# A change to a kernel

A Trainium2 kernel in raw Bass. Each change is traced through the code before it is run; then its result is given, and at the end why.

## The inputs

From the reference program:

~~~python
D_MODEL = 1024
BATCH = 1
SEQ = 512
DEPTH = 1
CHUNK = 64
MIX_WIDTH = D_MODEL
CONV_W = MIX_WIDTH // 2
LRU_W = MIX_WIDTH - CONV_W
N_CONV_HEADS = 8
N_LRU_HEADS = 8
CONV_HD = CONV_W // N_CONV_HEADS
LRU_HD = LRU_W // N_LRU_HEADS
SHORT_CONV_K = 3
LRU_CONV_K = 4
LRU_C = 8.0
N_IN = 3 * CONV_W + 2 * LRU_W
PEER_HEADS = 8
PEER_TOPK = 16
N_KEYS = 128
N_EXPERTS = N_KEYS * N_KEYS
PEER_DK = 128
PEER_DK_HALF = PEER_DK // 2
PEER_BLOCK = 128
EPS = 1e-6
Q_BLOCK = 128
A_HEADS = 8
A_HEAD_DIM = 64
A_WIDTH = A_HEADS * A_HEAD_DIM
B_HEADS = 8
B_Q_RANK = 256
B_KV_RANK = 128
B_NOPE = 64
B_ROPE = 32
B_V_DIM = 64
B_WIDTH = B_HEADS * B_V_DIM
ROPE_BASE = 10000.0
FFN_HIDDEN = 2816
NORM_EPS = 1e-6
NEG_INF = -1e30
IN_SIZES = (A_WIDTH, A_WIDTH, A_WIDTH, A_HEADS, B_Q_RANK, B_KV_RANK, B_ROPE, D_MODEL, D_MODEL)
IN_WIDTH = 3 * A_WIDTH + A_HEADS + B_Q_RANK + B_KV_RANK + B_ROPE + 2 * D_MODEL
_drawn_inputs = setup_inputs
def setup_inputs(seed=0):
    out = dict(first_inputs(seed))
    for name, value in second_inputs(seed + 1).items():
        if name != "x":
            out[name + "_2"] = value
    return out
def setup_inputs(seed=0):
    import zlib
    import numpy as np
    out = dict(_drawn_inputs(seed))
    spreads = {}
    factors = {'norm1_g': 4.772,
     'conv_b_b': 2.77,
     'b_r': 8.0,
     'b_i': 8.0,
     'gn_a': 8.0,
     'gn_b': 8.0,
     'norm2_g': 6.252,
     'norm_mix_g_2': 3.368,
     'q_a_norm_g_2': 8.0,
     'kv_a_norm_g_2': 8.0,
     'b_gate_2': 8.0,
     'norm_ffn_g_2': 6.956}
    for name, (base, spread) in spreads.items():
        noise = np.random.default_rng([zlib.crc32(name.encode()), seed]).standard_normal(out[name].shape)
        drawn = base * np.exp(spread * noise) if base else spread * noise
        out[name] = __import__('jax').numpy.asarray(drawn.astype(out[name].dtype))
    for name, factor in factors.items():
        out[name] = (out[name] * factor).astype(out[name].dtype)
    return out
~~~

## The kernel

This version passes the check below. Parts that the changes do not touch are left out, as marked.

~~~python
import math
from contextlib import ExitStack
import numpy as np
import concourse.bass as bass
from concourse import mybir
F32 = mybir.dt.float32
F32R = mybir.dt.float32r
I32 = mybir.dt.int32
U32 = mybir.dt.uint32
ALU = mybir.AluOpType
ACT = mybir.ActivationFunctionType
AX_X = mybir.AxisListType.X
P = 128
T = 512
D = 1024
KD = D // P
TB = T // P
# ... lines 18 to 20 left out
HEADS = 8
HEAD_DIM = 64
LRU_C = 8.0
TOPK = 16
# ... lines 25 to 36 stand in the diff
NOPE = 64
FFN_TILES = 22
# ... lines 39 to 43 left out
SPLIT = 3
# ... lines 45 to 47 left out
ROWS_AT = 256
TOGETHER = 2
HEAD_SUMS = 16
# ... lines 51 to 62 left out
CONST_AT = {}
# ... lines 64 to 68 left out
def two_pi_parts(scale, bits, n):
    rest, parts = 2 * math.pi * scale, []
    for _ in range(n):
        unit = 2.0 ** (math.floor(math.log2(rest)) + 1 - bits)
        part = math.floor(rest / unit) * unit
# ... lines 74 to 79 left out
    def inc(self, key):
        self.count += self.step
        if self.counting:
            assert key not in self.values, key
            self.values[key] = self.count
        assert self.values[key] == self.count, key
        return self.sem, self.step
# ... lines 87 to 89 left out
        return key in self.values
# ... lines 91 to 94 left out
class Banks:
    def __init__(self, tensors):
        self.tensors, self.order, self.at = tensors, [], {}
    def take(self, key):
        self.at[key] = len(self.order) % len(self.tensors)
        self.order.append(key)
        return self.tensors[self.at[key]]
# ... lines 102 to 125 left out
MIX_ORDER = list(range(KEPT, N_GROUPS)) + list(range(KEPT))
PLAN = weight_plan()
BLOCK_AT = {name: n for n, name in enumerate(PLAN)}
# ... lines 129 to 141 left out
def build(nc, a, out_cols, values, counting):
    with ExitStack() as ctx:
        def sb(name, shape, dt=F32, scope=ctx):
            return scope.enter_context(nc.sbuf_tensor(name, shape, dt))
        def sem(name):
            return ctx.enter_context(nc.semaphore(name))
        def signal(name, step=1):
            return Signal(sem(name), step, values.setdefault(name, {}), counting)
# ... lines 150 to 160 left out
        columns_landed = signal("columns_landed", 16)
        consts_landed = signal("consts_landed", 16)
# ... lines 163 to 169 stand in the diff
        weight_landed = [signal(f"weight{i}_landed", 16) for i in range(2)]
        position_landed = signal("position_landed", 16)
# ... lines 172 to 182 left out
        banks = Banks([ctx.enter_context(nc.psum_tensor(f"bank{i}", [P, T], F32)) for i in range(N_BANKS)])
# ... lines 184 to 186 left out
        scope = ExitStack()
        x = sb("residual", [P, KD, T], F32, scope)
        scope.close()
        scope = ExitStack()
# ... lines 191 to 193 left out
        scope = ExitStack()
        latent_kv_hi = sb("latent_kv_hi", [P, T], F32R, scope)
        latent_kv_lo = sb("latent_kv_lo", [P, T], F32R, scope)
# ... lines 197 to 209 stand in the diff
        table = sb("rotation_table", [P, T])
# ... lines 211 to 213 left out
        scope = ExitStack()
# ... lines 215 to 227 left out
        u_fac = sb("u_fac", [P, 4, T], F32, scope)
# ... lines 229 to 234 stand in the diff
        decay, minus_decay = lam_t[:, 3, :], lam_t[:, 4, :]
# ... lines 236 to 238 left out
        y_hi = [h_hi[:, c, :] for c in range(4)] + [lru_hi[:, c, :] for c in range(4)]
# ... lines 240 to 246 stand in the diff
        sums16 = sb("sums", [P, 4, TOPK, TOPK], F32, route)
        best = sb("best", [P, HEADS, TOPK], F32, route)
# ... lines 249 to 251 left out
        chosen = sb("chosen", [P, 3, HEADS * TOPK], F32, route)
# ... lines 253 to 259 left out
        scores = sb("scores", [P, TB, HEADS, 2, N_KEYS], F32, route)
        column_at = half_at[:].rearrange("p c h s -> p c (h s)")
# ... lines 262 to 282 stand in the diff
        att = ExitStack()
        h_scale = sb("h_scale", [P, T], F32, att)
# ... lines 285 to 290 stand in the diff
        final_rstd = sb("final_rstd", [P, T], F32, att)
        stats = sb("att_stats", [P, 64, 3], F32, att)
        k_rot = sb("k_rot", [P, T], F32R, att)
        cosine = sb("cosine", [P, T], F32, att)
        scope = ExitStack()
# ... lines 296 to 298 left out
        scope = ExitStack()
# ... lines 300 to 302 left out
        scope = ExitStack()
# ... lines 304 to 309 left out
        scope = ExitStack()
# ... lines 311 to 346 left out
        scope = ExitStack()
# ... lines 348 to 352 left out
        def const(name):
            lo, hi = CONST_AT[name]
            return consts[:, lo:hi]
        def col(name, i=0):
            c = COLUMN_AT[name] + i
            return columns[:, c:c + 1]
# ... lines 359 to 364 left out
        ADA_ROWS = {0: 0, 1: 1, 3: 2, 4: 3, 8: 4, 9: 5, 11: 6, 12: 7}
# ... lines 366 to 374 left out
        def ada_done(j):
            return pe["ada", j] if j in ADA_ROWS else dve["ada", j]
        PAIR = {}
# ... lines 378 to 383 stand in the diff
        def held_bank(k):
            return banks["held", k] if k < N_BANKS else stat_bank
# ... lines 386 to 405 left out
        for tb in range(1, TB):
            step = 2 if tb == TB - 1 else 1
            ROUTED_AT.append([ROUTED_AT[-1][-1] + 1 + step * n for n in range(ROUTE_STEPS)])
        TURNED_AT = {ROUTED_AT[tb][-1] + 1: tb for tb in range(SCATTERED, TB)}
# ... lines 410 to 418 stand in the diff
            t0 = 4 * quad + 2 * half
            return stage[(tb * P + t0) // TOK % 2][:, :, :, t0 % TOK:t0 % TOK + 2].rearrange("p g j t -> p (g j) t")
        def placed_part(tb, quad, half, part):
            return banks["place", tb, quad, half][:].rearrange("p (t h n) -> p h n t", t=2, h=2)[:, part]
        def tensor():
            M = nc.tensor
            def take(key):
                bank = banks.take(key)
                before = banks.before(key)
                for done in (act, dve):
# ... lines 429 to 454 stand in the diff
                return M.matmul(bank, w_l, m_h, start=False, stop=stop)
            def sums(key, tiles, at, groups=False, blocks=range(TB)):
# ... lines 457 to 470 left out
            h_hi_tiles, h_lo_tiles = tiles_of(h_hi), tiles_of(h_lo)
# ... lines 472 to 482 left out
            def shift_columns(half):
                M.wait_ge(*act["ada_row", half])
                for q in range(4):
                    at = ROWS_AT + 4 * half + q
# ... lines 487 to 489 left out
            rows = sorted(ADA_ROWS)
# ... lines 491 to 493 left out
            row = [take(("ada_row", half)) for half in range(2)]
# ... lines 495 to 505 left out
            ready = h_ready("h1")
# ... lines 507 to 613 left out
            for h in range(HEADS + 1):
                if 2 <= h < HEADS:
                    product(("q", h), BLOCK_AT["w_q", h], h_hi_tiles, h_lo_tiles)
                if h:
# ... lines 618 to 620 left out
                    for c in range(2):
                        bank = take(("score", h - 1, c))
                        for tb in range(TB):
                            ins = M.matmul(bank[:, tb * N_KEYS:(tb + 1) * N_KEYS],
                                           q_tile[64 * c:64 * c + 64, (h - 1) % 2, tb * P:(tb + 1) * P],
# ... lines 626 to 632 stand in the diff
                for n in range(3):
                    ins = M.transpose(bank[:, n * P:(n + 1) * P], chosen[:, n, :], const("ident"))
# ... lines 635 to 645 left out
            for j in range(AHEAD * GROUP):
                if j in TURNED_AT:
# ... lines 648 to 653 stand in the diff
                    for n in range(GROUP):
                        hidden_product((g + 1) * GROUP + n)
                m_hi, m_lo = mixed[PAIR[g]]
# ... lines 657 to 668 stand in the diff
                if s == 0:
                    M.wait_ge(*pool["x2_added", 0, 6])
# ... lines 671 to 685 left out
            def queries(n):
# ... lines 687 to 690 left out
                for key in names:
                    take(key)
                    at = key[1] if n == 0 else key[1] + (2 if key[0] == "q_swap" else 0)
# ... lines 694 to 741 left out
            def gate_part(n, half):
                b = BLOCK_AT["w_gates2", n]
                hi, lo = w_hi[b % SPLIT], w_lo[b % SPLIT]
# ... lines 745 to 794 left out
            def att_values(head_no):
# ... lines 796 to 802 left out
                for kb in range(TB):
                    blocks = slice(4 * kb, 3 * kb + TB)
                    hi, lo = v_hi[kind][:, kb, pair], v_lo[kind][:, kb, pair]
# ... lines 806 to 809 left out
            def branch(name, k, first):
                side = 4 if first else 0
                product((name, k), BLOCK_AT["w_" + name, k // 2], tiles_of(att_hi[:, side:side + 4], 4),
                        tiles_of(att_lo[:, side:side + 4], 4), (lambda tile: att_split(side + tile)) if k == 0 else None,
                        order=range(4), at=k % 2 * 512)
# ... lines 815 to 861 left out
            for m in range(KD - 1):
                bank = take(("down", m))
                for c in range(3):
                    n = BLOCK_AT["w_ffn_down", m, c]
                    width = block_width(n) // P
# ... lines 867 to 904 left out
        def scalar():
# ... lines 906 to 925 left out
            def root(key, at, n, width):
                S.activation(rms[:, at:at + n], stat_bank[:, at:at + n], ACT.Sqrt, bias=col("eps"),
                             scale=1.0 / width).then_inc(*act.inc(key))
# ... lines 929 to 994 left out
            def head_squares(tiles):
# ... lines 996 to 1006 left out
                at = HEAD_SUMS + 8 * tiles[0]
                S.wait_ge(*pe["head_sum", tiles[-1]])
                root(("head_root", tiles[0]), at, 8 * len(tiles), HEAD_DIM)
            def head_expand(tiles):
                for c in tiles:
                    at = HEAD_SUMS + 8 * c
# ... lines 1013 to 1075 left out
            for h in range(HEADS + 1):
                if h < HEADS:
# ... lines 1078 to 1083 left out
                    S.activation(q_tile[:, h % 2, :], banks["q", h][:], ACT.Copy).then_inc(*act.inc(("q", h)))
                if h:
                    for c in range(2):
                        S.wait_ge(*pe["score", h - 1, c])
                        S.activation(scores[:, :, h - 1, c, :], banks["score", h - 1, c][:].rearrange("p (t n) -> p t n", t=TB),
                                     ACT.Copy).then_inc(*act.inc(("score", h - 1, c)))
            def hidden_gelu(j):
# ... lines 1091 to 1095 left out
                if g > KEPT + 1 and n == 0:
                    S.wait_ge(*dve["mix_lo", g - 2, GROUP - 1])
                if g == KEPT + 1 and n in (0, HALF):
# ... lines 1099 to 1105 stand in the diff
                S.activation(w, w, ACT.Exp).then_inc(*act.inc(("softened", tb)))
            def turned(tb):
                S.wait_ge(*pe["turn", tb])
                if tb >= SCATTERED + 2:
                    S.wait_ge(*dve["hot", tb - 2, QUADS - 1])
                S.activation(route_hi[tb % 2][:], banks["turn", tb][:, 2 * P:3 * P], ACT.Copy).then_inc(*act.inc(("route_hi", tb)))
                S.activation(chosen_t[tb % 2][:].rearrange("p n t -> p (n t)"), banks["turn", tb][:, 0:3 * P], ACT.Copy) \
                    .then_inc(*act.inc(("turn", tb)))
            def placed(tb, quad):
                t0 = 4 * quad
                at, s = t0 % TOK, (tb * P + t0) // TOK
                if at == 0 and s >= SCATTERED * (P // TOK) + 2:
                    S.wait_ge(*stage_stored[s % 2][s - 2])
# ... lines 1119 to 1124 left out
            for j in range(AHEAD * GROUP):
                for tb in range(TB):
                    if ROUTED_AT[tb][-2] == j:
                        soften(tb)
                if j in TURNED_AT:
# ... lines 1130 to 1138 stand in the diff
                g = MIX_ORDER[i]
                S.wait_ge(*dve["mixed", g, n])
# ... lines 1141 to 1149 stand in the diff
                        mix_hi(i, n)
                        hidden_gelu((g + 1) * GROUP + n)
                for k in range(KD):
# ... lines 1153 to 1158 stand in the diff
                    if i == len(MIX_ORDER) - 1:
                        S.wait_ge(*dve["x2", g, k])
                        if k == 0:
                            S.wait_ge(*pe["v", MIX_ORDER[i - 1], KD - 1])
                        S.activation(h_hi[:, k, :], x[:, k, :], ACT.Copy, scale=gain_mix[:, k:k + 1]) \
                            .then_inc(*act.inc(("h3_hi", k)))
                        for s in range(2):
                            first = k == 0
                            if k > 1:
                                S.wait_ge(*pool["x2_added", s, k - 1])
                            S.activation(scaled[:, s, :] if first else square[:, s, :], x[:, k, :], ACT.Square,
                                         scale=col("final", k) if s else 1.0).then_inc(*act.inc(("x2_square", s, k)))
# ... lines 1171 to 1177 left out
            S.activation(r_new, r_new, ACT.Sqrt, bias=col("eps"), scale=1.0 / D).then_inc(*act.inc("x2_new"))
# ... lines 1179 to 1248 left out
            def exponent(u):
# ... lines 1250 to 1254 left out
                S.activation(prob[u % 4][:, 0:n], banks["att", u][:, 0:n], ACT.Exp, bias=stats[:, u, 0:1],
                             accum_out=stats[:, u, 1:2]).then_inc(*act.inc(("att", u)))
# ... lines 1257 to 1356 left out
        def vector():
# ... lines 1358 to 1369 left out
            def chain(ins, key=None):
                steps[0] += 1
                ins.then_inc(*dve.inc(key or ("step", steps[0])))
                V.wait_ge(*dve.now())
# ... lines 1374 to 1398 left out
            def low(key, dst, tmp, hi, shift=None):
                if shift is None:
                    V.tensor_tensor(dst, tmp, hi.bitcast(F32), ALU.subtract).then_inc(*dve.inc(key))
                else:
                    V.scalar_tensor_tensor(dst, tmp, shift, hi.bitcast(F32), ALU.add, ALU.subtract).then_inc(*dve.inc(key))
# ... lines 1404 to 1548 left out
            def add_to_x(k, product, key, gate=None, done=None):
                V.wait_ge(*pe[done or product])
                if gate is None:
                    V.tensor_tensor(x[:, k, :], banks[product][:], x[:, k, :], ALU.add).then_inc(*dve.inc(product))
                else:
                    V.scalar_tensor_tensor(x[:, k, :], banks[product][:], gate, x[:, k, :], ALU.mult, ALU.add) \
                        .then_inc(*dve.inc(product))
                dve.also(key, product)
# ... lines 1557 to 1616 left out
            def route_tokens(tb):
# ... lines 1618 to 1651 left out
                if tb < SCATTERED:
                    chain(V.tensor_copy(column_u, chosen[:, 1, :]))
                    chain(V.tensor_scalar(column_at[:, 0, :], column_u, 3, None, ALU.logical_shift_right))
# ... lines 1655 to 1667 stand in the diff
                if quad == 0:
                    V.wait_ge(*act["turn", tb])
# ... lines 1670 to 1672 left out
                elif tb > SCATTERED:
                    V.wait_ge(*pe["place", tb - 1, QUADS - N_HOT + quad])
# ... lines 1675 to 1678 left out
                for t in range(4):
                    for part, w in enumerate((route_hi[tb % 2][:].bitcast(F32), route_lo[tb % 2][:])):
                        steps[0] += 1
                        V.tensor_scalar(weights[:, t, part, :], const("iota"), placed[:, 1, t0 + t:t0 + t + 1],
                                        w[:, t0 + t:t0 + t + 1], ALU.is_equal, ALU.mult) \
                            .then_inc(*dve.inc(("hot", tb, quad) if (t, part) == (3, 1) else ("step", steps[0])))
            def placed_quad(tb, quad):
                for half in range(2):
# ... lines 1687 to 1692 stand in the diff
                next(routers[0])
            ada_columns(40, 48, 0.0, "gate2")
            for j in range(AHEAD * GROUP):
# ... lines 1696 to 1698 left out
                for tb, quad in QUADS_AT.get(j, ()):
                    make_hot(tb, quad)
                    if (tb, quad) in QUAD_BEFORE:
                        placed_quad(*QUAD_BEFORE[tb, quad])
                split_lo(BLOCK_AT["expert_u", j] + 2)
            placed_quad(*LAST_QUAD)
            late = []
            def finish_mix():
                if late:
# ... lines 1708 to 1714 stand in the diff
                g = MIX_ORDER[i]
                v = hidden[g % 2][:, n, :].rearrange("p (s t) -> p s t", t=TOK)
# ... lines 1717 to 1720 left out
                if g >= KEPT:
                    V.wait_ge(*act["u", g * GROUP + n])
                V.tensor_tensor(v, v, weight[g % 2][:, :, n, :], ALU.mult).then_inc(*dve.inc(("mixed", g, n)))
# ... lines 1724 to 1727 left out
            def table_steps():
# ... lines 1729 to 1732 left out
                for scale, parts in ((256.0, two_pi_parts(256.0, 10, 5)), (1.0, two_pi_parts(1.0, 14, 2))):
                    yield chain(V.tensor_scalar(turns[:], table[:], 1.0 / (2 * math.pi * scale), rounder, ALU.mult, ALU.add))
                    yield chain(V.tensor_scalar(turns[:], turns[:], -rounder, None, ALU.add))
                    for part in parts:
                        yield chain(V.scalar_tensor_tensor(table[:], turns[:], -part, table[:], ALU.mult, ALU.add))
                yield chain(V.tensor_scalar(table[:], table[:], col("phase"), None, ALU.add))
# ... lines 1739 to 1744 stand in the diff
                    for n in range(GROUP):
                        mix_tile(i, n)
                        split_lo(BLOCK_AT["expert_u", (g + 1) * GROUP + n] + 2)
                for k in range(KD):
                    split_lo(BLOCK_AT["expert_v", g * KD + k] + 2)
# ... lines 1750 to 1756 stand in the diff
                            .then_inc(*dve.inc(("x2", g, k)))
# ... lines 1758 to 1763 stand in the diff
                                               ALU.mult, ALU.subtract).then_inc(*dve.inc(("h3_lo", k)))
# ... lines 1765 to 1899 left out
                V.tensor_reduce(stats[:, u, 0:1], banks["att", u][:, 0:n], AX_X, ALU.max, negate=True) \
# ... lines 1901 to 2027 left out
        def gpsimd():
            G = nc.gpsimd
# ... lines 2030 to 2048 left out
            G.memset(zeros[:], 0.0).then_inc(*pool.inc("zeros"))
            split_lo(1)
            G.memset(padded[:, :, 0:3], 0.0).then_inc(*pool.inc("pad"))
            for i in range(8):
                split_lo(i + 2)
            G.memset(conv_pad[:, :, 0:2], 0.0).then_inc(*pool.inc("conv_pad"))
            for i in range(8, 18):
                split_lo(i + 2)
            def head_lo(c):
                G.wait_ge(*act["y_hi", c])
                G.tensor_tensor(y_lo[c], temporary(c), y_hi[c].bitcast(F32), ALU.subtract).then_inc(*pool.inc(("y_lo", c)))
# ... lines 2060 to 2068 left out
                if k < KD - 1:
                    x_adds("x1", k, act["x1_square", k])
# ... lines 2071 to 2090 stand in the diff
                    if i >= 2:
                        G.wait_ge(*dve["mix_lo", MIX_ORDER[i - 2], GROUP - 1])
                    G.dma_start(weight[g % 2][:].rearrange("p s j t -> p (s j t)"),
                                coefs[g].rearrange("p s j t -> p (s j t)")).then_inc(*weight_landed[g % 2].inc(g))
                    if g < KEPT:
                        G.wait_ge(*hidden_stored[g % 2][g, HALF])
                        G.dma_start(hidden[g % 2][:], hidden_store[g]).then_inc(*hidden_landed[g % 2].inc(g))
# ... lines 2098 to 2105 stand in the diff
                    if k:
                        G.wait_ge(*act["x2_square", s, k])
                        if k > 1:
                            G.wait_ge(*pool["x2_added", s, k - 1])
# ... lines 2110 to 2113 left out
            for u, (kind, h, i) in enumerate(UNITS):
                p = prob[u % 4][:, 0:(i + 1) * P]
                G.wait_ge(*dve["att_sum", u])
                G.tensor_scalar(p, p, stats[:, u, 2:3], None, ALU.mult).then_inc(*pool.inc(("att_prob", u)))
# ... lines 2118 to 2123 left out
            for f in range(FFN_TILES):
                G.wait_ge(*act["silu", f])
                if f == 0:
                    G.wait_ge(*act["ffn_scale"])
# ... lines 2128 to 2130 left out
        def sync():
# ... lines 2132 to 2189 left out
            Y.wait_ge(*dve["gain2"])
# ... lines 2191 to 2202 left out
            def store_stage(tb, quad):
                s = (tb * P + 4 * quad) // TOK
                Y.wait_ge(*dve["place", tb, quad, 1])
                Y.dma_start(coefs[:, :, s, :, :].rearrange("g p j t -> p g (j t)"),
                            stage[s % 2][:].rearrange("p g j t -> p g (j t)")).then_inc(*stage_stored[s % 2].inc(s))
            for j in range(AHEAD * GROUP):
                for here in QUADS_AT.get(j, ()):
                    if here in QUAD_BEFORE:
                        tb, quad = QUAD_BEFORE[here]
                        if 4 * quad % TOK == TOK - 4:
                            store_stage(tb, quad)
                load_weights(BLOCK_AT["expert_u", j] + 5)
                save_hidden(j)
                store_zeros()
            store_stage(*LAST_QUAD)
            save_hidden(AHEAD * GROUP)
            last = MIX_ORDER[-1]
            for k in range(KD):
                load_weights(BLOCK_AT["expert_v", last * KD + k] + 5)
                Y.wait_ge(*dve["x2", last, k])
# ... lines 2223 to 2233 left out
            def keys_twice(kind):
                for part in range(2):
                    Y.dma_start(key_hi[lo_rows(part), part::2, :].bitcast(F32), key_hi[hi_rows(part), part::2, :].bitcast(F32)) \
                        .then_inc(*k_twice[part].inc(kind))
# ... lines 2238 to 2301 left out
def lay_out(i):
    f32 = np.float32
    half = ROPE // 2
    row = np.arange(P)
    inv = (10000.0 ** (-np.arange(half, dtype=np.float64) / half)).astype(f32)
    is_cos = (row >= 64) & (row < 96)
    first = (row % 32) < half
# ... lines 2309 to 2362 left out
    out["w_out2"] = in_tiles(i["w_out_2"][0])
# ... lines 2364 to 2369 stand in the diff
    import concourse.bacc as bacc
# ... lines 2371 to 2380 left out
    got = np.asarray(r.results[0]["out_cols"])
    return np.ascontiguousarray(got.transpose(1, 0, 2).reshape(1, D, T).transpose(0, 2, 1))
~~~

## The check

Each version is built for the chip and then run in the instruction-level simulator with its race detector on. The run must end, and the outputs must be finite and agree with the reference within bounds. A version can fail by a data race, a semaphore race, a deadlock, NaN or inf, wrong values, a read of memory that it has not written, or a refusal by the build. The simulator fills memory that was never written with NaN and refuses most reads of bytes that still belong to an earlier tile.

## Change 1, to the kernel above

~~~diff
--- before.py
+++ after.py
@@ -25,12 +25,15 @@
 N_KEYS = 128
 GROUP = 8
 N_GROUPS = N_KEYS // GROUP
-AHEAD = 14
+AHEAD = 15
 KEPT = AHEAD - 1
 HALF = GROUP // 2
 N_HOT = 2
 TOK = 16
 QUADS = P // 4
+PICKED = 64
+DT = T - PICKED
+ROWS = 4
 SCATTERED = 2
 ROUTE_STEPS = HEADS + HEADS // 2 + 4 + 2
 ROPE = 32
@@ -163,7 +166,8 @@
         gate_w_landed = signal("gate_w_landed", 16)
         keys_landed = signal("keys_landed", 16)
         zeros_stored = [signal(f"zeros{tb}_stored", 16) for tb in range(SCATTERED)]
-        scattered = signal("scattered", 16)
+        scattered = [signal(f"scattered{tb}", 16) for tb in range(SCATTERED)]
+        rows_landed = [signal(f"rows{i}_landed", 16) for i in range(ROWS)]
         stage_stored = [signal(f"stage{i}_stored", 16) for i in range(2)]
         hidden_stored = [signal(f"hidden{i}_stored", 16) for i in range(2)]
         hidden_landed = [signal(f"hidden{i}_landed", 16) for i in range(2)]
@@ -197,13 +201,13 @@
         scope.close()
         v_b_lo = sb("v_b_lo", [P, TB, 512], F32R)
         ada = sb("ada", [P, 48])
-        gain2 = sb("gain2", [P, KD])
         ada_sum = sb("ada_sum", [P, 48])
         h_hi = sb("h_hi", [P, KD, T], F32R)
         h_lo = sb("h_lo", [P, KD, T], F32R)
         square = sb("square", [P, 2, T])
         scaled = sb("scaled", [P, 2, T])
         rms = sb("rms", [P, 96])
+        gain2 = sb("gain2", [P, KD])
         zeros = sb("zeros", [P, P])
         gain_mix = sb("gain_mix", [P, KD])
         gate_bias = sb("gate_bias", [P, 16])
@@ -229,6 +233,7 @@
         conv_pad = sb("conv_pad", [P, 2, T + 2], F32, scope)
         gate_c = sb("gate_c", [P, 2, T], F32, scope)
         a_square = sb("a_square", [P, T], F32, scope)
+        sb("lru_spacer", [P, HEADS], F32, scope)
         lru_hi = sb("lru_hi", [P, 4, T], F32R, scope)
         lru_lo = sb("lru_lo", [P, 4, T], F32R, scope)
         expanded = [a_square, sb("expanded", [P, T], F32, scope)]
@@ -240,7 +245,12 @@
         y_lo = [h_lo[:, c, :] for c in range(4)] + [lru_lo[:, c, :] for c in range(4)]
         scope.close()
         scope = ExitStack()
-        hidden = [sb(f"hidden{i}", [P, GROUP, T], F32, scope) for i in range(2)]
+        hidden = [sb(f"hidden{i}", [P, GROUP, DT], F32, scope) for i in range(2)]
+        own_x = sb("own_x", [P, D], F32, scope)
+        row_at = sb("row_at", [P, PICKED], U32, scope)
+        row_share = sb("row_share", [P, PICKED], F32, scope)
+        row_coef = sb("row_coef", [P, PICKED], F32, scope)
+        fold = sb("fold", [P, PICKED], F32, scope)
         route = ExitStack()
         top_s = sb("top_s", [P, HEADS, 2, TOPK], F32, route)
         top_i = sb("top_i", [P, HEADS, 2, TOPK], U32, route)
@@ -262,21 +272,24 @@
         column_f = half_f[:].rearrange("p c h s -> p c (h s)")
         place_f = sums16[:, 0].rearrange("p a b -> p (a b)")[:, 0:HEADS * TOPK]
         column_u = sums16[:, 1].rearrange("p a b -> p (a b)")[:, 0:HEADS * TOPK].bitcast(U32)
-        place_at = sb("place_at", [P, SCATTERED, HEADS * TOPK], U32, route)
-        share = sb("share", [P, SCATTERED, HEADS * TOPK], F32, route)
+        place_at = square[:, 0, 0:SCATTERED * HEADS * TOPK].rearrange("p (b c) -> p b c", b=SCATTERED).bitcast(U32)
+        share = square[:, 1, 0:SCATTERED * HEADS * TOPK].rearrange("p (b c) -> p b c", b=SCATTERED)
         q_tile = scaled
         keys = stage[1][:].rearrange("p g j t -> p (g j t)")[:, 0:HEADS * N_KEYS].rearrange("p (h n) -> p h n", h=HEADS)
         route.close()
-        weight = [sb(f"weight{i}", [P, T // TOK, GROUP, TOK], F32, scope) for i in range(2)]
+        weight = [sb(f"weight{i}", [P, DT // TOK, GROUP, TOK], F32, scope) for i in range(2)]
         mixed_hi = sb("mixed_hi", [P, GROUP, T], F32R, scope)
         mixed_lo = sb("mixed_lo", [P, GROUP, T], F32R, scope)
         mixed = [(mixed_hi, mixed_lo), (h_hi, h_lo)]
         position = sb("position", [P, T], I32, scope)
         turns = sb("turns", [P, T], F32, scope)
+        own_sum = sb("own_sum", [P, D], F32, scope)
+        rows = [sb(f"rows{i}", [P, D], F32, scope)[:] for i in range(2)] \
+            + [t[:].rearrange("p k t -> p (k t)") for t in (square, scaled)]
         scope.close()
-        hidden_store = nc.dram_tensor("hidden_store", [KEPT, P, GROUP, T], F32, kind="Internal")
-        coef_store = nc.dram_tensor("expert_coefs", [N_GROUPS * P * T * GROUP, 1], F32, kind="Internal")
-        coefs = coef_store[:].rearrange("(g p s j t) o -> g p s j (t o)", g=N_GROUPS, p=P, s=T // TOK, j=GROUP)
+        hidden_store = nc.dram_tensor("hidden_store", [KEPT, P, GROUP, DT], F32, kind="Internal")
+        coef_store = nc.dram_tensor("expert_coefs", [N_GROUPS * P * DT * GROUP, 1], F32, kind="Internal")
+        coefs = coef_store[:].rearrange("(g p s j t) o -> g p s j (t o)", g=N_GROUPS, p=P, s=DT // TOK, j=GROUP)
         x_store = nc.dram_tensor("x_store", [P, KD, T], F32, kind="Internal")
         rot_store = nc.dram_tensor("rotated_queries", [MASKED, HEADS, T], F32, kind="Internal")
         gate_store = nc.dram_tensor("gate_store", [P, 16, T], F32, kind="Internal")
@@ -285,6 +298,7 @@
         ident_r = sb("ident_r", [P, P], F32R, att)
         causal_r = sb("causal_r", [P, P], F32R, att)
         pick_r = sb("pick_r", [P, HEADS], F32R, att)
+        sb("att_spacer", [P, HEADS], F32, att)
         scope = ExitStack()
         bias_r = sb("key_bias", [P, T], F32R, scope)
         scope.close()
@@ -378,6 +392,9 @@
         for i, g in enumerate(MIX_ORDER):
             second = N_GROUPS - 1 - KEPT
             PAIR[g] = (i - second + 1) % 2 if i >= second else 0
+        ROW_STEPS = {}
+        for q in range(2 * PICKED):
+            ROW_STEPS.setdefault(divmod(GROUP + q * (N_GROUPS - 2) * GROUP // (2 * PICKED), GROUP), []).append(q)
         def beside_u(g):
             return KEPT <= g < N_GROUPS - 1
         HELD = [g for g in MIX_ORDER if not beside_u(g)]
@@ -410,9 +427,10 @@
         QUADS_AT = {}
         for tb in range(SCATTERED, TB):
             first = ROUTED_AT[tb][-1] + 3
-            room = min(QUADS, AHEAD * GROUP - 2 - first)
-            for quad in range(QUADS):
-                QUADS_AT.setdefault(first + quad * room // QUADS, []).append((tb, quad))
+            n_quads = min(QUADS, (DT - tb * P) // 4)
+            room = min(n_quads, AHEAD * GROUP - 2 - first)
+            for quad in range(n_quads):
+                QUADS_AT.setdefault(first + quad * room // n_quads, []).append((tb, quad))
         in_order = [q for j in sorted(QUADS_AT) for q in QUADS_AT[j]]
         QUAD_BEFORE, LAST_QUAD = dict(zip(in_order[1:], in_order)), in_order[-1]
         def placed_at(tb, quad, half):
@@ -429,26 +447,27 @@
                     if before in done:
                         M.wait_ge(*done[before])
                 return bank
-            def partial(key, bank, n, m_hi, m_lo, tiles, start, stop, ready=None):
+            def partial(key, bank, n, m_hi, m_lo, tiles, start, stop, ready=None, width=T):
                 hi, lo = w_hi[n % SPLIT], w_lo[n % SPLIT]
                 M.wait_ge(*hi_done[n])
                 for i, (c, k) in enumerate(tiles):
                     if ready:
                         for done in ready(k):
                             M.wait_ge(*done)
-                    M.matmul(bank[:], hi[:, c:c + P], m_lo[k], start=start and i == 0, stop=False)
-                    M.matmul(bank[:], hi[:, c:c + P], m_hi[k], start=False, stop=False)
+                    M.matmul(bank[:, 0:width], hi[:, c:c + P], m_lo[k][:, 0:width], start=start and i == 0, stop=False)
+                    M.matmul(bank[:, 0:width], hi[:, c:c + P], m_hi[k][:, 0:width], start=False, stop=False)
                 M.wait_ge(*lo_done(n))
                 for i, (c, k) in enumerate(tiles):
-                    ins = M.matmul(bank[:], lo[:, c:c + P], m_hi[k], start=False, stop=stop and i == len(tiles) - 1)
+                    ins = M.matmul(bank[:, 0:width], lo[:, c:c + P], m_hi[k][:, 0:width], start=False,
+                                   stop=stop and i == len(tiles) - 1)
                 block_over[n] = key
                 return ins
             def tiles_of(m, n=KD):
                 return [m[:, k, :] for k in range(n)]
-            def product(key, n, m_hi, m_lo, ready=None, order=range(KD), at=0):
+            def product(key, n, m_hi, m_lo, ready=None, order=range(KD), at=0, width=T):
                 bank = take(key)
                 tiles = [(at + k * P, k) for k in order]
-                partial(key, bank, n, m_hi, m_lo, tiles, True, True, ready).then_inc(*pe.inc(key))
+                partial(key, bank, n, m_hi, m_lo, tiles, True, True, ready, width).then_inc(*pe.inc(key))
             def three(bank, w_h, w_l, m_h, m_l, start, stop):
                 M.matmul(bank, w_h, m_l, start=start, stop=False)
                 M.matmul(bank, w_h, m_h, start=False, stop=False)
@@ -626,7 +645,16 @@
                                            keys[64 * c:64 * c + 64, h - 1, :], start=True, stop=True)
                         ins.then_inc(*pe.inc(("score", h - 1, c)))
             def hidden_product(j):
-                product(("u", j), BLOCK_AT["expert_u", j], h_hi_tiles, h_lo_tiles)
+                product(("u", j), BLOCK_AT["expert_u", j], h_hi_tiles, h_lo_tiles, width=DT)
+            def own_tokens():
+                for c in range(2):
+                    bank = take(("own_x", c))
+                    for k in range(4):
+                        for part in (h_hi, h_lo):
+                            ins = M.matmul(bank[:, k * P:(k + 1) * P],
+                                           part[:, 4 * c + k, DT:T].bitcast(F32).unsqueeze(1).broadcast_to([P, 2, PICKED]),
+                                           const("ident"), start=part is h_hi, stop=part is h_lo)
+                    ins.then_inc(*pe.inc(("own_x", c)))
             def turn_chosen(tb):
                 bank = take(("turn", tb))
                 M.wait_ge(*dve["routed", tb])
@@ -648,6 +676,8 @@
                     turn_chosen(TURNED_AT[j])
                 for tb, quad in QUADS_AT.get(j, ()):
                     place(tb, quad)
+                if j == 1:
+                    own_tokens()
                 hidden_product(j)
             for i, g in enumerate(MIX_ORDER):
                 if beside_u(g):
@@ -657,12 +687,16 @@
                 for k in range(KD):
                     ready = (lambda n: [act["mix_hi", g, n], dve["mix_lo", g, n]]) if k == 0 else None
                     if beside_u(g):
-                        product(("v", g, k), BLOCK_AT["expert_v", g * KD + k], tiles_of(m_hi), tiles_of(m_lo), ready)
+                        product(("v", g, k), BLOCK_AT["expert_v", g * KD + k], tiles_of(m_hi), tiles_of(m_lo), ready, width=DT)
                     else:
                         if g == HELD[0] and k < N_BANKS:
                             take(("held", k))
+                        if g == HELD[-1]:
+                            M.wait_ge(*dve["fold"])
+                            M.wait_ge(*dve["row", 2 * PICKED - 1])
+                            M.matmul(held_bank(k)[:, DT:T], own_sum[:, k * P:(k + 1) * P], fold[:], start=False, stop=False)
                         partial(("v", g, k), held_bank(k), BLOCK_AT["expert_v", g * KD + k], tiles_of(m_hi), tiles_of(m_lo),
-                                [(n * P, n) for n in range(GROUP)], g == HELD[0], g == HELD[-1], ready).then_inc(*pe.inc(("v", g, k)))
+                                [(n * P, n) for n in range(GROUP)], g == HELD[0], g == HELD[-1], ready, DT).then_inc(*pe.inc(("v", g, k)))
             product("small", BLOCK_AT["w_small2", 0], h_hi_tiles, h_lo_tiles, h_ready("h3"))
             product(("latent", 0), BLOCK_AT["w_latent2", 0], h_hi_tiles, h_lo_tiles)
             for s, n in ((0, 0), (1, 1)):
@@ -1099,7 +1133,14 @@
                     S.wait_ge(*hidden_stored[g % 2][g - 2, n])
                 if j == 0:
                     S.wait_ge(*dve["gate2"])
-                S.activation(hidden[g % 2][:, n, :], banks["u", j][:], ACT.Gelu).then_inc(*act.inc(("u", j)))
+                S.activation(hidden[g % 2][:, n, :], banks["u", j][:, 0:DT], ACT.Gelu).then_inc(*act.inc(("u", j)))
+            def own_tokens():
+                for c in range(2):
+                    S.wait_ge(*pe["own_x", c])
+                    S.activation(own_x[:, c * T:(c + 1) * T], banks["own_x", c][:], ACT.Copy).then_inc(*act.inc(("own_x", c)))
+            def row_gelu():
+                S.wait_ge(*dve["row", PICKED - 1])
+                S.activation(row_coef[:], row_coef[:], ACT.Gelu).then_inc(*act.inc("row_gelu"))
             def soften(tb):
                 w = chosen[:, 2, :].rearrange("p (h s) -> p h s", h=HEADS)
                 S.wait_ge(*dve["shifted", tb])
@@ -1130,9 +1171,11 @@
                     turned(TURNED_AT[j])
                 for tb, quad in QUADS_AT.get(j, ()):
                     placed(tb, quad)
+                if j == 1:
+                    own_tokens()
                 hidden_gelu(j)
-            S.wait_ge(*stage_stored[0][T // TOK - 2])
-            S.wait_ge(*stage_stored[1][T // TOK - 1])
+            S.wait_ge(*stage_stored[0][DT // TOK - 2])
+            S.wait_ge(*stage_stored[1][DT // TOK - 1])
             def mix_hi(i, n):
                 if i >= len(MIX_ORDER):
                     return
@@ -1141,9 +1184,9 @@
                 if n == 0 and i:
                     for pair_over in [MIX_ORDER[b] for b in range(i) if PAIR[MIX_ORDER[b]] == PAIR[g]][-1:]:
                         S.wait_ge(*pe["v", pair_over, KD - 1])
-                    if PAIR[g] and not PAIR[MIX_ORDER[i - 1]] and i > 1:
+                    if PAIR[g] and not PAIR[MIX_ORDER[i - 1]]:
                         S.wait_ge(*pe["u", N_KEYS - 1])
-                S.activation(mixed[PAIR[g]][0][:, n, :], hidden[g % 2][:, n, :], ACT.Copy).then_inc(*act.inc(("mix_hi", g, n)))
+                S.activation(mixed[PAIR[g]][0][:, n, 0:DT], hidden[g % 2][:, n, :], ACT.Copy).then_inc(*act.inc(("mix_hi", g, n)))
             for i, g in enumerate(MIX_ORDER):
                 if beside_u(g):
                     for n in range(GROUP):
@@ -1153,6 +1196,8 @@
                     split_hi(BLOCK_AT["expert_v", g * KD + k] + 3)
                     if not (KEPT <= g < N_GROUPS - 2):
                         mix_hi(i + 1, k)
+                    if PICKED in ROW_STEPS.get((i, k), ()):
+                        row_gelu()
                     if i == len(MIX_ORDER) - 2 and k == KD - 1:
                         S.wait_ge(*dve["angle"])
                         S.activation(table[:], table[:], ACT.Sin).then_inc(*act.inc("sine"))
@@ -1655,13 +1700,20 @@
                     chain(V.tensor_scalar(column_at[:, 1, :], column_u, GROUP - 1, None, ALU.bitwise_and))
                     chain(V.tensor_copy(column_f, column_at))
                     chain(V.scalar_tensor_tensor(place_f, column_f[:, 0, :], float(P), chosen[:, 0, :], ALU.mult, ALU.add))
-                    chain(V.tensor_scalar(place_f, place_f, float(T * GROUP), col("token"), ALU.mult, ALU.add))
+                    chain(V.tensor_scalar(place_f, place_f, float(DT * GROUP), col("token"), ALU.mult, ALU.add))
                     chain(V.scalar_tensor_tensor(place_f, column_f[:, 1, :], float(TOK), place_f, ALU.mult, ALU.add))
                     chain(V.tensor_scalar(place_at[:, tb, :], place_f, float(tb * P * GROUP), None, ALU.add))
                     w_out = share[:, tb, :].rearrange("p (h s) -> p h s", h=HEADS)
                 else:
                     w_out = w
                 chain(V.tensor_tensor(w_out, w, total[:, 1, :].unsqueeze(2).broadcast_to([P, HEADS, TOPK]), ALU.mult), ("routed", tb))
+                if tb == TB - 1:
+                    for half, to in enumerate((slice(64, 128), slice(0, 64))):
+                        slots = slice(half * PICKED, (half + 1) * PICKED)
+                        V.tensor_copy(row_share[to, :], chosen[64:128, 2, slots]).then_inc(*dve.inc(("row_share", half)))
+                        chain(V.scalar_tensor_tensor(row_coef[to, :], chosen[64:128, 0, slots], float(N_KEYS), chosen[64:128, 1, slots],
+                                                     ALU.mult, ALU.add))
+                        chain(V.tensor_copy(row_at[to, :], row_coef[to, :]), ("row_at", half))
                 yield
             def make_hot(tb, quad):
                 hot, weights, placed, t0 = one_hot[quad % N_HOT], hot_weight[quad % N_HOT], chosen_t[tb % 2], 4 * quad
@@ -1687,6 +1739,7 @@
                     V.wait_ge(*act["placed", tb, quad, half])
                     at = placed_at(tb, quad, half)
                     V.tensor_tensor(at, placed_part(tb, quad, half, 1), at, ALU.add).then_inc(*dve.inc(("place", tb, quad, half)))
+            V.tensor_tensor(fold[:], const("ident")[:, 0:PICKED], const("ident")[:, PICKED:P], ALU.add).then_inc(*dve.inc("fold"))
             routers = [route_tokens(tb) for tb in range(TB)]
             for h in range(HEADS):
                 ada_tile(40 + h)
@@ -1708,7 +1761,7 @@
                     g, n = late.pop()
                     hi, lo = mixed[PAIR[g]]
                     V.wait_ge(*act["mix_hi", g, n])
-                    low(("mix_lo", g, n), lo[:, n, :], hidden[g % 2][:, n, :], hi[:, n, :])
+                    low(("mix_lo", g, n), lo[:, n, 0:DT], hidden[g % 2][:, n, :], hi[:, n, 0:DT])
             def mix_tile(i, n):
                 if i >= len(MIX_ORDER):
                     return
@@ -1739,6 +1792,24 @@
                 yield chain(V.tensor_scalar(turns[:], table[:], math.pi, -2 * math.pi, ALU.is_gt, ALU.mult))
                 yield chain(V.tensor_tensor(table[:], table[:], turns[:], ALU.add))
                 yield chain(V.tensor_scalar(table[:], table[:], 3.1415925, -3.1415925, ALU.min, ALU.max), "angle")
+            def row_step(q):
+                kind, s = divmod(q, PICKED)
+                row = rows[q % ROWS]
+                if q == 0:
+                    V.wait_ge(*act["own_x", 1])
+                if q == PICKED:
+                    V.wait_ge(*act["row_gelu"])
+                    chain(V.tensor_tensor(row_coef[:], row_coef[:], row_share[:], ALU.mult), "row_coef")
+                V.wait_ge(*rows_landed[q % ROWS][q])
+                if kind == 0:
+                    V.tensor_tensor_reduce(out=row, in0=row, in1=own_x[:], scale=1.0, scalar=0.0, op0=ALU.mult, op1=ALU.add,
+                                           accum_out=row_coef[:, s:s + 1]).then_inc(*dve.inc(("row", q)))
+                elif s == 0:
+                    V.tensor_scalar(own_sum[:], row, row_coef[:, 0:1], None, ALU.mult).then_inc(*dve.inc(("row", q)))
+                else:
+                    V.wait_ge(*dve["row", q - 1])
+                    V.scalar_tensor_tensor(own_sum[:], row, row_coef[:, s:s + 1], own_sum[:], ALU.mult, ALU.add) \
+                        .then_inc(*dve.inc(("row", q)))
             turning = table_steps()
             for i, g in enumerate(MIX_ORDER):
                 if beside_u(g):
@@ -1750,7 +1821,9 @@
                     if not (KEPT <= g < N_GROUPS - 2):
                         mix_tile(i + 1, k)
                     if beside_u(g):
-                        add_to_x(k, ("v", g, k), ("x2", g, k), ada[:, 40 + k:41 + k])
+                        V.wait_ge(*pe["v", g, k])
+                        V.scalar_tensor_tensor(x[:, k, 0:DT], banks["v", g, k][:, 0:DT], ada[:, 40 + k:41 + k], x[:, k, 0:DT],
+                                               ALU.mult, ALU.add).then_inc(*dve.inc(("v", g, k)))
                     elif g == HELD[-1]:
                         V.wait_ge(*pe["v", g, k])
                         V.scalar_tensor_tensor(x[:, k, :], held_bank(k)[:], ada[:, 40 + k:41 + k], x[:, k, :], ALU.mult, ALU.add) \
@@ -1758,6 +1831,8 @@
                         dve.also(("held", k), ("x2", g, k))
                     if i >= len(MIX_ORDER) - KEPT:
                         next(turning, None)
+                    for q in ROW_STEPS.get((i, k), ()):
+                        row_step(q)
                     if i == len(MIX_ORDER) - 1:
                         V.wait_ge(*act["h3_hi", k])
                         V.scalar_tensor_tensor(h_lo[:, k, :], x[:, k, :], gain_mix[:, k:k + 1], h_hi[:, k, :].bitcast(F32),
@@ -2071,20 +2146,23 @@
             for h in range(HEADS):
                 split_lo(BLOCK_AT["w_q", h] + 2)
             split_lo(BLOCK_AT["expert_u", 2])
+            SCATTER_ORDER = [(0, h) for h in range(3)] + [(tb, h + 3 * (1 - tb)) for h in range(5) for tb in range(SCATTERED)] \
+                + [(1, h) for h in range(5, HEADS)]
+            for tb, h in SCATTER_ORDER:
+                if h == 0:
+                    G.wait_ge(*zeros_stored[tb][N_GROUPS - 1])
+                    G.wait_ge(*dve["routed", tb])
+                else:
+                    G.wait_ge(*scattered[tb][h - 1, TOPK - 1])
+                for n in range(TOPK):
+                    c = h * TOPK + n
+                    G.indirect_dma_start(out=coef_store[:], out_offset=bass.IndirectOffsetOnAxis(ap=place_at[:, tb, c:c + 1], axis=0),
+                                         in_=share[:, tb, c:c + 1], in_offset=None, compute_op=ALU.add) \
+                        .then_inc(*scattered[tb].inc((h, n)))
             for tb in range(SCATTERED):
-                G.wait_ge(*zeros_stored[tb][N_GROUPS - 1])
-                G.wait_ge(*dve["routed", tb])
-                for h in range(HEADS):
-                    if h:
-                        G.wait_ge(*scattered[tb, h - 1, TOPK - 1])
-                    for n in range(TOPK):
-                        c = h * TOPK + n
-                        G.indirect_dma_start(out=coef_store[:], out_offset=bass.IndirectOffsetOnAxis(ap=place_at[:, tb, c:c + 1], axis=0),
-                                             in_=share[:, tb, c:c + 1], in_offset=None, compute_op=ALU.add) \
-                            .then_inc(*scattered.inc((tb, h, n)))
-            G.wait_ge(*scattered[SCATTERED - 1, HEADS - 1, TOPK - 1])
-            G.wait_ge(*stage_stored[0][T // TOK - 2])
-            G.wait_ge(*stage_stored[1][T // TOK - 1])
+                G.wait_ge(*scattered[tb][HEADS - 1, TOPK - 1])
+            G.wait_ge(*stage_stored[0][DT // TOK - 2])
+            G.wait_ge(*stage_stored[1][DT // TOK - 1])
             def load_group(i):
                 if i < len(MIX_ORDER):
                     g = MIX_ORDER[i]
@@ -2098,8 +2176,24 @@
             load_group(0)
             load_group(1)
             G.dma_start(position[:], a["positions"]).then_inc(*position_landed.inc("position"))
-            for i in range(2, len(MIX_ORDER)):
-                load_group(i)
+            def load_rows(q):
+                kind, s = divmod(q, PICKED)
+                if q >= ROWS:
+                    G.wait_ge(*dve["row", q - ROWS])
+                G.indirect_dma_start(out=rows[q % ROWS], out_offset=None, in_=a[("rows_u", "rows_v")[kind]],
+                                     in_offset=bass.IndirectOffsetOnAxis(ap=row_at[:, s:s + 1], axis=0)) \
+                    .then_inc(*rows_landed[q % ROWS].inc(q))
+            for half in range(2):
+                G.wait_ge(*dve["row_at", half])
+            load_group(2)
+            for i in range(1, len(MIX_ORDER)):
+                steps_here = [q for k in range(KD) for q in ROW_STEPS.get((i, k), ())]
+                for n, q in enumerate(steps_here):
+                    load_rows(q)
+                    if n == ROWS - 1:
+                        load_group(i + 2)
+                if len(steps_here) < ROWS:
+                    load_group(i + 2)
             last = MIX_ORDER[-1]
             for k in range(KD - 1):
                 for s in range(2):
@@ -2364,6 +2458,8 @@
     out["w_ffn_gate"] = in_tiles(i["w_ffn_gate_2"][0])
     out["w_ffn_up"] = in_tiles(i["w_ffn_up_2"][0])
     out["w_ffn_down"] = in_tiles(i["w_ffn_down_2"][0])
+    out["rows_u"] = i["expert_u"][0]
+    out["rows_v"] = i["expert_v"][0]
     out["positions"] = np.broadcast_to(i["positions_2"][0], (P, T))
     return {k: np.ascontiguousarray(v) for k, v in out.items()}
 def kernel(**inputs):
~~~

### Trace

1. Hunks, in order.
- Constants: `AHEAD` 14→15, so `KEPT` 13→14; new `PICKED`=64, `DT`=448, `ROWS`=4.
- Semaphores: `scattered` becomes one per token block; four `rows_landed`.
- Layout: `gain2` moves, `lru_spacer` and `att_spacer` are added, `hidden`, `weight`, `hidden_store` and `coef_store` narrow to `DT`. New are `own_x`, `row_at`, `row_share`, `row_coef`, `fold`, `own_sum` and `rows` (two of its own, plus `square` and `scaled`). `place_at` and `share` move into `square`.
- `ROW_STEPS`; `QUADS_AT` limited to 448 tokens.
- PE: `width` in `partial`/`product`, `own_tokens`, a fold matmul into the held banks.
- ACT: narrow gelu, `own_tokens`, `row_gelu`, and `and i > 1` removed in `mix_hi`.
- DVE: row indices, `fold`, narrow `low`, `row_step`, narrow x update.
- Pool: scatter order, `load_rows`, new `load_group` order.
- Host: `rows_u`, `rows_v`.

2. Group order. `N_GROUPS` = 128/8 = 16. Before, `MIX_ORDER` = [13,14,15,0,…,12]; now it is [14,15,0,…,13], still 16 long. `beside_u(g)` is `KEPT <= g < N_GROUPS - 1`: before 13 and 14, now 14 alone. `HELD` is [15,0,…,13]. Loop i=0 makes u group 15, so u is finished after i=0.

3. `PAIR`. `second = N_GROUPS - 1 - KEPT` was 2 and is now 1. `(i - second + 1) % 2 if i >= second else 0` gave before i=0,1→0, i=2→1, …, i=14→1, i=15→0. Now it gives i=0→0, i=1→1, i=2→0, …, i=14→0, i=15→1. With `mixed = [(mixed_hi, mixed_lo), (h_hi, h_lo)]`, the first h use is i=1. Does it overwrite `h_hi` while u products read it? `mix_hi(1, 0)` meets `PAIR[g] and not PAIR[MIX_ORDER[i - 1]]`, now without `i > 1`, so `S.wait_ge(*pe["u", N_KEYS - 1])` holds. The first use closes.

4. The last use of that alternation. At i=15, g=13, operands are now `m_hi, m_lo = mixed[PAIR[g]]` = `h_hi`, `h_lo`. PE runs, for k=0..7, `partial(("v", g, k), held_bank(k), …, tiles_of(m_hi), tiles_of(m_lo), [(n * P, n) for n in range(GROUP)], …)`: each k reads all eight tiles of `h_hi` and `h_lo`, columns 0:448.

ACT at i=15, k=0 runs `S.wait_ge(*dve["x2", g, k])`, then `S.wait_ge(*pe["v", MIX_ORDER[i - 1], KD - 1])`, then `S.activation(h_hi[:, k, :], x[:, k, :], ACT.Copy, scale=gain_mix[:, k:k + 1])`. Does either wait cover PE's remaining reads of tile 0? `dve["x2", 13, 0]` follows `V.wait_ge(*pe["v", g, k])` with k=0, so it proves only that v(13,0) has finished. The second wait names `MIX_ORDER[14]` = 12, an earlier group. PE still has v(13,1) to v(13,7) to run, and each reads `h_hi[:, 0, 0:448]`. ACT's `split_hi` calls ahead of this write can wait for a weight slot's earlier user, but the look-ahead is 3 blocks over `SPLIT`=3 slots, so nothing there reaches v(13,7).

Before the change i=15 had pair 0 (`mixed_hi`) and the last h user was i=14, which the `MIX_ORDER[i - 1]` wait covered exactly. Now the parity is off by one and the wait names the wrong group.

5. The companion write. DVE at i=15 does `V.wait_ge(*act["h3_hi", k])` and writes `h_lo[:, k, :]`. With k=0 it follows the ACT write, again before v(13,1) to v(13,7), which read `h_lo[:, 0, 0:448]` as `m_lo`. This is a second unordered pair. Engines run independently, as the Trainium skill's architecture page states, and only semaphores order them. PE could not be ahead by luck: before its write at k=0 ACT has split only up to v(13,2), so the later products of the group are still to come.

6. Held banks with 448 columns. The first matmul of g=15 has `start=True` on columns 0:448; the fold matmul at g=13 writes `[:, DT:T]` with `start=False`. Are its bits clear? The Trainium skill's PSUM page says that a first matmul clears the whole 2 KiB bank over the quadrants written, so columns 448:512 are overwritten first. `M.wait_ge(*dve["row", 2 * PICKED - 1])` orders `own_sum`. DVE reads the whole bank after `pe["v", 13, k]`. It closes.

7. Row schedule. `ROW_STEPS` places q at 8 + q·112//128: q=0 at (1,0), q=64 at (8,0), q=127 at 8+111=119, which is (14,7). Pool loads q after `dve["row", q - 4]`; q=0..3 need no wait for a row. Does `load_group(i + 2)` block rows? It comes after four rows of trip i and waits `mix_lo` of `MIX_ORDER[i]`; the last tile of that is finished by DVE at (i-1,7), in `mix_tile(i, 7)`, which needs `load_group(i)`, issued in an earlier trip. No cycle. At i=14 and 15 the load is empty.

8. Gelu handover. At (8,0) ACT's `row_gelu` waits row 63, which DVE does at (7,7); DVE's row 64 waits `row_gelu` after its own `mix_tile(9, 0)`, which ACT's `mix_hi(9, 0)` needs. Both waits can be met.

9. `square` and `scaled` as row buffers. `place_at` and `share` lie in `square`; Pool waits for both `scattered[tb][HEADS - 1, TOPK - 1]` before any row load. `q_tile = scaled` is last read by score matmuls, before `row_at` is produced. The later `x2_square` writes follow `dve["x2", 13, 0]`, after row 127 on DVE. These close.

10. `own_x`: PE takes the bank with the key that ACT increments, `("own_x", c)`; DVE waits `act["own_x", 1]`. The stationary operand broadcasts 64 tokens twice to 128 columns, matching `fold`, where token = p mod 64. Row halves write partitions 64:128 and 0:64 from inputs both starting at 64, so input quadrants agree. `fold` is written early over an area that older tiles share; the waits ahead of it are left out, so nothing is decided from it.

11. Weighing. Step 4 is the firm fault: ACT rewrites `h_hi` tile 0 without waiting for the seven later products of the last group that read it; step 5 repeats it on `h_lo`. It would also corrupt values, but the race detector meets the unordered pair first. The printed lines show no earlier build refusal or deadlock. The forecast is a data race at the last mixed group.

Verdict before the run: it fails with a data race (chance of passing: 4 in 100).

### Result

The version was refused by the build.

~~~text
AssertionError: matmul: the stationary operand (lhsT) lowers to [[4096, 128], [0, 2], [1, 64]], which must be a [K, M] pattern with exactly one free dimension (got 3 dims including the partition dim); slice or rearrange lhsT so its free dims merge (the compiler back end: "RHS AP can only have one free dimension")
  line 2475, in kernel: build(nc, aps, out, values, counting)
  line 2374, in build: tensor()
  line 680, in tensor: own_tokens()
  line 654, in own_tokens: ins = M.matmul(bank[:, k * P:(k + 1) * P],
~~~

## Trying a fix

The message refuses the `lhsT` in `own_tokens`: `[4096, 128]` is the partition dimension of `h_hi` (8 × 512 elements a row), `[0, 2]` comes from `broadcast_to([P, 2, PICKED])`, and `[1, 64]` is `DT:T`. Steps 0 and 1 cannot merge, so two free dimensions remain. The new `own_tokens` hunk set it off; step 10 of the trace passed it. A repair can supply the 64 tokens on both output halves from one-dimensional stationary slices. Two products, into partitions 0:64 and 64:128, need no buffer. No other printed new matmul has such an operand.

Steps 4 and 5 name a second fault that this refusal hides. Waiting for `v(13,7)` at k=0 would stop ACT before its later `split_hi` calls, so the h3 writes move to the last k.

~~~diff
--- before.py
+++ after.py
@@ -651,8 +651,9 @@
                     bank = take(("own_x", c))
                     for k in range(4):
-                        for part in (h_hi, h_lo):
-                            ins = M.matmul(bank[:, k * P:(k + 1) * P],
-                                           part[:, 4 * c + k, DT:T].bitcast(F32).unsqueeze(1).broadcast_to([P, 2, PICKED]),
-                                           const("ident"), start=part is h_hi, stop=part is h_lo)
+                        for half in range(2):
+                            for part in (h_hi, h_lo):
+                                ins = M.matmul(bank[half * PICKED:(half + 1) * PICKED, k * P:(k + 1) * P],
+                                               part[:, 4 * c + k, DT:T].bitcast(F32),
+                                               const("ident"), start=part is h_hi, stop=part is h_lo)
                     ins.then_inc(*pe.inc(("own_x", c)))
             def turn_chosen(tb):
@@ -1204,8 +1205,9 @@
                     if i == len(MIX_ORDER) - 1:
                         S.wait_ge(*dve["x2", g, k])
-                        if k == 0:
-                            S.wait_ge(*pe["v", MIX_ORDER[i - 1], KD - 1])
-                        S.activation(h_hi[:, k, :], x[:, k, :], ACT.Copy, scale=gain_mix[:, k:k + 1]) \
-                            .then_inc(*act.inc(("h3_hi", k)))
+                        if k == KD - 1:
+                            S.wait_ge(*pe["v", g, KD - 1])
+                            for n in range(KD):
+                                S.activation(h_hi[:, n, :], x[:, n, :], ACT.Copy, scale=gain_mix[:, n:n + 1]) \
+                                    .then_inc(*act.inc(("h3_hi", n)))
                         for s in range(2):
                             first = k == 0
@@ -1835,7 +1837,9 @@
                         row_step(q)
                     if i == len(MIX_ORDER) - 1:
-                        V.wait_ge(*act["h3_hi", k])
-                        V.scalar_tensor_tensor(h_lo[:, k, :], x[:, k, :], gain_mix[:, k:k + 1], h_hi[:, k, :].bitcast(F32),
-                                               ALU.mult, ALU.subtract).then_inc(*dve.inc(("h3_lo", k)))
+                        if k == KD - 1:
+                            for n in range(KD):
+                                V.wait_ge(*act["h3_hi", n])
+                                V.scalar_tensor_tensor(h_lo[:, n, :], x[:, n, :], gain_mix[:, n:n + 1], h_hi[:, n, :].bitcast(F32),
+                                                       ALU.mult, ALU.subtract).then_inc(*dve.inc(("h3_lo", n)))
             V.wait_ge(*act["sine"])
             chain(V.tensor_scalar(table[:], table[:], col("sign"), None, ALU.mult), "table")
~~~

Each stationary slice now has one free dimension of 64, and the two output halves lie in different quadrants, so neither `start` clears the other's bits. ACT and DVE rewrite `h_hi` and `h_lo` only after `v(13,7)`; all weight splits for that group are issued by then, so no cycle arises. The risks are an output that starts at partition 64, left-out code that counts on the earlier h3 order, and the early `fold` write over an older tile. A pass is somewhat likelier than not. Chance of passing: 60 in 100.

The patched version deadlocked.

~~~text
DeadlockException: Deadlock detected!
simulate(): machine quiescent with 18 timeline(s) still parked — deadlock:
  core 0 I-14441: parked on SemWait { wait: SyncWait { sync_type: semaphore, id: 100, ant_name: Some("tensor_done"), wait_mode: sem_ge_imm, wait_value: Some(297), wait_reg: None }, receive_overhead_ns: 8 }
  core 0 I-14443: parked on DeviceAcquire { device: Engine { engine: Activation, component: WAIT_STAGE }, role: OTHER, parts: DeviceParts { mask: 65535, mode: 0 } }
  core 0 I-19051: parked on SemWait { wait: SyncWait { sync_type: semaphore, id: 104, ant_name: Some("weights_hi_done"), wait_mode: sem_ge_imm, wait_value: Some(143), wait_reg: None }, receive_overhead_ns: 7 }
  core 0 I-19053: parked on DeviceAcquire { device: Engine { engine: DVE, component: WAIT_STAGE }, role: OTHER, parts: DeviceParts { mask: 65535, mode: 0 } }
[cut]
~~~

### A second try, on top of the first

The first refusal is gone: the build passes, and another fault that it hid now shows. The message, which is cut, has ACT parked on `tensor_done` 297 and DVE on `weights_hi_done` 143. These likely lie inside the u loop. Change 1 set `n_quads` to 16 for block 3 while `AHEAD` grew, so `room` is likely capped at 16 and the last quad comes about 20 trips before the loop ends, where it stood near the end before. Its two banks are freed only by `placed_quad(*LAST_QUAD)` after DVE's loop. With seven banks, five u products follow and the next `take` waits for that add. ACT waits for the product, DVE's `split_lo` for ACT. The add must move one trip behind the last quad, which holds for any `ROUTED_AT`.

~~~diff
--- before.py
+++ after.py
@@ -1756,6 +1756,7 @@
                     if (tb, quad) in QUAD_BEFORE:
                         placed_quad(*QUAD_BEFORE[tb, quad])
+                if j == max(QUADS_AT) + 1:
+                    placed_quad(*LAST_QUAD)
                 split_lo(BLOCK_AT["expert_u", j] + 2)
-            placed_quad(*LAST_QUAD)
             late = []
             def finish_mix():
~~~

At the trip after the last quad, PE and ACT have all they need to finish its placement, so DVE's add can complete and the banks rotate again. That quad starts no later than trip 117 of 120, so the add is always issued, and the later stage store still waits for it. Still untested are the mixed groups with their row loads and the moved h3 writes. One of them may hold a further fault, so the odds are only a little better than even. Chance of passing: 60 in 100.

The patched version passed the check.

The pass confirms that the half-height matmuls build and that the last quad's earlier add ends the deadlock. No run reported the `h_hi` race. The patch cures the faults; only `S.wait_ge(*pe["v", g, KD - 1])` is redundant after `dve["x2", g, k]`. "With seven banks" and "five u products follow" rest on left-out lines, as do the "about 20 trips" and the parked instructions' places. A simulator pass settles nothing about the chip.

## Why change 1 failed

The build's rule, from the message, is that lhsT must be "a [K, M] pattern with exactly one free dimension". No printed line protected this call; the operand is new with the change. The builder asserts at the first such call, while it emits `tensor()`.

The deadlock has its own rule: a bank that rotates back is handed out only after its last user on ACT or DVE is done, so that user must stand in program order before any wait that depends on the next taker. DVE added the last quad after its whole u loop. That was safe only while, of the takes that followed that quad on PE, those on which DVE's waits in that loop depend were fewer than would bring its bank round again. The cap `min(n_quads, AHEAD * GROUP - 2 - first)`, with 16 quads in block 3 and a longer loop, likely let more follow. The add one trip behind the quad depends on nothing that PE takes later.

On a chip. The build refuses this version, so no program exists and nothing reaches a chip.

The trace in hindsight. Step 10 met the faulty operand and went wrong: "The stationary operand broadcasts 64 tokens twice to 128 columns, matching `fold`". It checked which token lands on which partition and assumed that the access pattern is legal for lhsT. Writing out its pairs would have shown a zero-step dimension that cannot merge, unlike the plain slices `hi[:, c:c + P]` used elsewhere as stationary operands.

Step 11's "The printed lines show no earlier build refusal or deadlock" is false for the refusal, which the printed operand shows, and so is its forecast of a data race as the result. The first patched version then deadlocked, though the printed lines alone do not prove that deadlock. Step 1 listed "`QUADS_AT` limited to 448 tokens", but no step asked how many trips now stand between the last quad and `placed_quad(*LAST_QUAD)`, although the exact distance rests on left-out lines.

The race of steps 4 and 5 was never reported by a run. The printed code supports it: `h_hi` and `h_lo` are group 13's operands, and `S.wait_ge(*pe["v", MIX_ORDER[i - 1], KD - 1])` names group 12. The patched version writes those tiles only at the last k, after v(13,7). As a build assertion comes before any run, the race could not have been the first failure.

To carry over. When a change adds a matmul whose stationary operand is broadcast or reshaped, write out its step and count pairs and check that the free dimensions merge into one; a zero-step repeat in front of a longer run does not. When it shortens a schedule inside a loop, count again how many takes stand between the last scheduled item and the code after the loop that frees its banks.
